# A change to a kernel

A Trainium2 kernel in raw Bass. Each change is traced through the code before it is run; then its result is given, and at the end why.

## The inputs

From the reference program:

~~~python
D_MODEL = 1024
BATCH = 1
SEQ = 512
DEPTH = 1
DEC_BATCH = 1
DEC_SEQ = 256
PAST_LEN = 128
A_HEADS = 4
A_HD = 64
A_VD = 2 * A_HD
A_ROT = A_HD // 4
A_THETA = 500000.0
Q_BLOCK = 128
R_HEADS = 4
R_DK = 64
R_DV = 2 * R_DK
R_CHUNK = 128
R_THETA = 10000.0
N_GROUPS = 4
EXPERTS_PER_GROUP = 8
N_EXPERTS = N_GROUPS * EXPERTS_PER_GROUP
TOP_K = 2
D_EXPERT = 512
EXPERT_BLOCK = 256
EPS = 1e-6
A_QK_W = A_HEADS * 2 * A_HD
A_V_W = A_HEADS * A_VD
R_QK_W = R_HEADS * R_DK
R_V_W = R_HEADS * R_DV
IN_WIDTHS = (A_QK_W, A_QK_W, A_V_W, R_QK_W, R_QK_W, R_V_W, R_V_W, D_MODEL, D_MODEL)
D_IN = sum(IN_WIDTHS)
kernel_name = 'hybrid_diffattn_retention_hmoe'
_drawn_inputs = setup_inputs
def setup_inputs(seed: int = 0) -> dict:
    key = jax.random.key(seed)
    ks = jax.random.split(key, 24)
    f32 = jnp.float32
    def nrm(k, shape, scale):
        return jax.random.normal(k, shape, f32) * scale
    base_decay = jnp.log(-jnp.log1p(-(2.0 ** (-5.0 - jnp.arange(R_HEADS, dtype=f32)))))
    return {
        'x_prompt': nrm(ks[0], (BATCH, SEQ, D_MODEL), 1.0),
        'x_sample': nrm(ks[1], (DEC_BATCH, DEC_SEQ, D_MODEL), 1.0),
        'attn_norm_g': 1.0 + nrm(ks[2], (DEPTH, D_MODEL), 0.02),
        'w_in': nrm(ks[3], (DEPTH, D_MODEL, D_IN), D_MODEL ** -0.5),
        'lam_q1': nrm(ks[4], (DEPTH, A_HD), 0.1),
        'lam_k1': nrm(ks[5], (DEPTH, A_HD), 0.1),
        'lam_q2': nrm(ks[6], (DEPTH, A_HD), 0.1),
        'lam_k2': nrm(ks[7], (DEPTH, A_HD), 0.1),
        'subln_g': 1.0 + nrm(ks[8], (DEPTH, A_VD), 0.02),
        'ret_decay_f': base_decay[None, :] + nrm(ks[9], (DEPTH, R_HEADS), 0.05),
        'ret_decay_b': base_decay[None, :] + nrm(ks[10], (DEPTH, R_HEADS), 0.05),
        'w_pa': nrm(ks[11], (DEPTH, A_V_W, D_MODEL), A_V_W ** -0.5),
        'w_pb': nrm(ks[12], (DEPTH, R_V_W, D_MODEL), R_V_W ** -0.5),
        'w_out': nrm(ks[13], (DEPTH, D_MODEL, D_MODEL), D_MODEL ** -0.5),
        'ffn_norm_g': 1.0 + nrm(ks[14], (DEPTH, D_MODEL), 0.02),
        'w_rg': nrm(ks[15], (DEPTH, D_MODEL, N_GROUPS), D_MODEL ** -0.5),
        'b_rg': nrm(ks[16], (DEPTH, N_GROUPS), 0.01),
        'w_re': nrm(ks[17], (DEPTH, N_GROUPS, D_MODEL, EXPERTS_PER_GROUP), D_MODEL ** -0.5),
        'b_re': nrm(ks[18], (DEPTH, N_GROUPS, EXPERTS_PER_GROUP), 0.01),
        'w1': nrm(ks[19], (DEPTH, N_EXPERTS, D_MODEL, D_EXPERT), D_MODEL ** -0.5),
        'w3': nrm(ks[20], (DEPTH, N_EXPERTS, D_MODEL, D_EXPERT), D_MODEL ** -0.5),
        'w2': nrm(ks[21], (DEPTH, N_EXPERTS, D_EXPERT, D_MODEL), D_EXPERT ** -0.5),
        'final_norm_g': 1.0 + nrm(ks[22], (D_MODEL,), 0.02),
    }
def setup_inputs(seed=0):
    import zlib
    import numpy as np
    out = dict(_drawn_inputs(seed))
    spreads = {}
    factors = {'subln_g': 2.948,
     'b_rg': 15.713,
     'b_re': 7.74,
     'final_norm_g': 22.544,
     'ffn_norm_g': 2.703}
    for name, (base, spread) in spreads.items():
        noise = np.random.default_rng([zlib.crc32(name.encode()), seed]).standard_normal(out[name].shape)
        drawn = base * np.exp(spread * noise) if base else spread * noise
        out[name] = jnp.asarray(drawn.astype(out[name].dtype))
    for name, factor in factors.items():
        out[name] = (out[name] * factor).astype(out[name].dtype)
    return out
~~~

## The kernel

This version passes the check below. Parts that the changes do not touch are left out, as marked.

~~~python
from contextlib import ExitStack
import concourse.bass as bass
from concourse import mybir
F32 = mybir.dt.float32
F32R = mybir.dt.float32r
I32 = mybir.dt.int32
U32 = mybir.dt.uint32
ALU = mybir.AluOpType
ACT = mybir.ActivationFunctionType
AX = mybir.AxisListType
P = 128
D = 1024
KC = D // P
# ... lines 14 to 32 left out
KB = 1024
RELW = 7 * P
PIECE = 2048
RAWS = 6
HLS = 4
ZP = 2 * NCH
PP = 8
PRE = ZP + PP
# ... lines 41 to 47 left out
    _c[_name] = (_n, _n + _w)
    _n += _w
NCST = _n
def constants():
    import numpy as np
    t = np.zeros((P, NCST), np.float32)
    def put(name, v):
        a, b = _c[name]
        t[:, a:b] = v
    i = np.arange(P)
    put("ident", np.eye(P))
    put("tri", (i[:, None] < i[None, :]).astype(np.float32))
    put("ones", 1.0)
    put("rel", np.arange(RELW)[None, :] - 3 * P - i[:, None])
    for rot, theta, cn, sn in ((16, 500000.0, "cosA", "sinA"), (64, 10000.0, "cosR", "sinR")):
        inv = np.float32(theta) ** (-np.arange(0, rot, 2, dtype=np.float32) / np.float32(rot))
        inv = inv.astype(np.float32)
        ang = (np.arange(512, dtype=np.float32)[:, None] * inv[None, :]).astype(np.float32)
        for f, n in ((np.cos, cn), (np.sin, sn)):
            v = f(ang.astype(np.float64)).astype(np.float32).reshape(4, P, rot // 2)
            put(n, v.transpose(1, 0, 2).reshape(P, -1))
    e = np.arange(NE)
    put("e128", e * CAP)
    put("grank", NG - np.arange(NG))
    put("erank", EPG - e % EPG)
    put("iota", np.arange(P))
    put("thr", CAP * np.arange(1, MAXB))
    put("quart", QR * np.arange(1, 4))
    put("tok", i[:, None] + P * np.arange(NT)[None, :])
    return t
def hybrid_layer(nc, A):
    ctx = ExitStack()
    base = (nc.sbuf_base + 63) // 64 * 64
    RAW_O, HL_O, D_O, E_O = 0, 48 * KB, 112 * KB, 160 * KB
# ... lines 82 to 87 stand in the diff
    xTl = at("xTl", D_O + 24 * KB, [P, KC, T], F32R)
    oTh = [at(f"oTh{b}", D_O + b * 12 * KB, [P, H, T], F32R) for b in range(2)]
    oTl = [at(f"oTl{b}", D_O + (2 + b) * 12 * KB, [P, H, T], F32R) for b in range(2)]
    mTh = [at(f"mTh{s}", D_O + s * 4 * KB, [P, KC, P], F32R) for s in range(2)]
    mTl = [at(f"mTl{s}", D_O + 8 * KB + s * 4 * KB, [P, KC, P], F32R) for s in range(2)]
    x2 = at("x2", D_O + 16 * KB, [P, NT, D])
    CST_O = E_O
    cst = at("cst", CST_O, [P, NCST])
    W_O = CST_O + (NCST * 4 + 63) // 64 * 64
    off = [W_O]
    def small(name, shape, dt=F32):
        n = 4
        for s in shape[1:]:
            n *= s
        t = at(name, off[0], shape, dt)
        off[0] += (n + 31) // 32 * 32
        return t
    gn1 = small("gn1", [P, KC])
    ssq = small("ssq", [P, 32])
    rstd = small("rstd", [P, 32])
    rs_a = small("rs_a", [P, 32])
    gsub = small("gsub", [P, 1])
    lamv = small("lamv", [P, 4])
    decay = small("decay", [P, 8])
    mx = small("mx", [P, 2, 2])
    nm = small("nm", [P, 2, 2])
    sume = small("sume", [P, 2, 2])
    rc = small("rc", [P, 2, 2])
    gates = small("gates", [P, 2, NT])
    slotf = small("slotf", [P, 2, NT])
    sloti = small("sloti", [P, 2, NT], U32)
    idxt = small("idxt", [P, NB + 1], I32)
    gq = small("gq", [P, 4, NT, NG])
    v6 = small("v6", [P, 9, NT])
# ... lines 122 to 127 left out
    F_O = off[0]
# ... lines 129 to 138 left out
    zqk = [at("zqk0", F_O, [P, 4, 1024]), at("zqk1", RAW_O, [P, 2, 1024])]
    zr = [at("zr0", F_O + 16 * KB, [P, 4, 512]), at("zr1", RAW_O + 8 * KB, [P, 2, 512])]
    zv = [at("zv0", HL_O + 24 * KB, [P, 4, 512]), at("zv1", RAW_O + 12 * KB, [P, 2, 512])]
    zvr = [at("zvr0", HL_O + 32 * KB, [P, 4, 512]), at("zvr1", RAW_O + 16 * KB, [P, 2, 512])]
    zgr = [at("zgr0", HL_O + 40 * KB, [P, 4, 512]), at("zgr1", RAW_O + 20 * KB, [P, 2, 512])]
# ... lines 144 to 147 left out
    wdec = at("wdec", RAW_O + 32 * KB, [P, H, RELW])
# ... lines 149 to 152 left out
    oun = [at("oun0", F_O + 20 * KB, [P, 4, 512]), at("oun1", RAW_O, [P, 2, 512])]
    yun = [at("yun0", F_O + 28 * KB, [P, 4, 512]), at("yun1", RAW_O + 4 * KB, [P, 2, 512])]
# ... lines 155 to 171 left out
    run = at("run", D_O + 7 * KB + 128, [P, 2, NE // 2 + NE])
    first = at("first", D_O + 7 * KB + 512, [P, NE])
    last_row = at("last_row", D_O + 7 * KB + 640, [P, NE])
    bt = at("bt", D_O + 8 * KB, [P, (MAXB - 1) * NE])
    sbf = at("sbf", D_O + 9 * KB + 640, [P, 2, 2, NT])
    Bt = at("Bt", D_O + 10 * KB, [P, 2 * NT, NB + 1])
    Rt = at("Rt", D_O + 12 * KB + 512, [P, NT, P])
    XT_O = D_O
    eTh = at("eTh", XT_O, [P, KC, P], F32R)
    eTl = at("eTl", XT_O + 4 * KB, [P, KC, P], F32R)
    hTh = at("hTh", XT_O + 8 * KB, [P, 4, P], F32R)
    hTl = at("hTl", XT_O + 10 * KB, [P, 4, P], F32R)
    sg = at("sg", XT_O + 12 * KB, [P, 512])
    hh = at("hh", XT_O + 14 * KB, [P, 512])
    xg = at("xg", XT_O + 40 * KB, [P, D])
    ystage = at("ystage", XT_O + 44 * KB, [P, D])
    ehi = whi + [at(f"whi{s}", F_O + s % 4 * 8 * KB, [P, PIECE], F32R) for s in (4, 5)]
    elo = wlo + [at(f"wlo{s}", F_O + (2 + s % 4) * 8 * KB, [P, PIECE], F32R) for s in (4, 5)]
    ya = [[at(f"ya{t}{k}", RAW_O + (2 * t + k) * 4 * KB, [P, D]) for k in range(2)] for t in range(NT)]
    gf = at("gf", HL_O, [P, D])
    yo = [at(f"yo{t}", HL_O + (1 + t) * 4 * KB, [P, D]) for t in range(NT)]
    fj = [at(f"fj{s}", HL_O + (7 + s) * 4 * KB, [P, D]) for s in range(2)]
    ps = [ctx.enter_context(nc.psum_tensor(f"ps{i}", [P, 512], F32)) for i in range(8)]
    def C(name):
        a, b = _c[name]
        return cst[:, a:b]
    ident = C("ident")
    z_d = nc.dram_tensor("z_scratch", [T, D_IN], F32, kind="Internal").ap()
    xn_d = nc.dram_tensor("xn_scratch", [T, D], F32, kind="Internal").ap()
    y_d = nc.dram_tensor("y_scratch", [NB * CAP, D], F32, kind="Internal").ap()
    def sem(name):
        return ctx.enter_context(nc.semaphore(name))
    with ctx:
        s_cst = sem("s_cst")
# ... lines 206 to 211 stand in the diff
        s_pe = sem("s_pe")
        s_sq = sem("s_sq")
        s_dv = sem("s_dv")
        s_rstd1 = sem("s_rstd1")
        s_xs = sem("s_xs")
        s_nT = sem("s_nT")
        s_nth = sem("s_nth")
        s_ntc = sem("s_ntc")
        s_ntl = sem("s_ntl")
        s_zmm = sem("s_zmm")
        s_zev = sem("s_zev")
        s_zst = [sem(f"s_zst{s}") for s in range(4)]
        s_zlq = [sem(f"s_zlq{s}") for s in range(2)]
        s_zlv = [sem(f"s_zlv{s}") for s in range(2)]
        s_decay = sem("s_decay")
        s_lame = sem("s_lame")
        s_warg = sem("s_warg")
        s_wexp = sem("s_wexp")
        s_gsub = sem("s_gsub")
        s_rotv = sem("s_rotv")
        s_rotp = sem("s_rotp")
        s_pl = sem("s_pl")
        s_osq = sem("s_osq")
        s_sg = sem("s_sg")
        s_silu = sem("s_silu")
        s_rstd2 = sem("s_rstd2")
        s_ony = sem("s_ony")
        s_qT = sem("s_qT")
        s_qTc = sem("s_qTc")
        s_sc = sem("s_sc")
        s_sc0 = sem("s_sc0")
        s_mx = sem("s_mx")
        s_ex = sem("s_ex")
        s_a = sem("s_a")
# ... lines 246 to 318 left out
        e_w = {"w1": A["w1"][0].rearrange("e (p c) f -> e p (c f)", c=KC),
               "w3": A["w3"][0].rearrange("e (p c) f -> e p (c f)", c=KC),
               "w2": A["w2"][0].rearrange("e (p c) n -> e p (c n)", c=4)}
# ... lines 322 to 324 left out
        def rest_done(eng, e, j):
            if j == 1:
                eng.wait_ge(s_lo1, e + 1)
            else:
                eng.wait_ge(s_lo, 5 * e + (PRE + j + (j == 0)))
        def expert_of(eng, b):
            return eng.value_load(served[0:1, bass.ds(b, 1)], min_val=0, max_val=NE)
# ... lines 332 to 334 left out
        def rotary(eng, link, v, half, cs, sn, tmp):
# ... lines 336 to 343 left out
            eng.tensor_tensor(x1, r[0], r[1], ALU.subtract)
            link(eng.tensor_tensor(x2_, r[2], r[3], ALU.add))
        @block.sync
        def _(sp):
# ... lines 348 to 356 left out
            def z_piece(i, j):
                c = bass.ds(i * 1024 + (j // 2) * 512, 512)
                sp.dma_start(raw[j][:, :].rearrange("p (c n) -> p c n", n=512),
                             w_in[:, 4 * (j % 2):4 * (j % 2) + 4, c]).then_inc(s_raw[j], 16)
# ... lines 361 to 367 left out
            def z_pieces(i):
                for j in range(4):
                    sp.wait_ge(s_lo, 4 * i + (j - 3))
# ... lines 371 to 386 left out
            sp.wait_ge(s_lo, ZP)
# ... lines 388 to 392 left out
            def p_piece(p):
                slot = (3 + p) % RAWS
                dst = raw[slot][:, :].rearrange("p (c n) -> p c n", n=512)
                if p < 4:
                    src = w_pab[p % 2][:, :, (p // 2) * 512:(p // 2) * 512 + 512]
                else:
                    q = p - 4
                    src = w_out[:, 4 * (q % 2):4 * (q % 2) + 4, (q // 2) * 512:(q // 2) * 512 + 512]
                sp.dma_start(dst, src).then_inc(s_raw[slot], 16)
# ... lines 402 to 409 left out
                sp.wait_ge(s_zst[k], 16 * NCH * NT // 4)
            sp.wait_ge(s_rm, 24)
            p_piece(1)
            p_piece(2)
            sp.wait_ge(s_oTl, 8)
            gate_half(0)
            gate_half(1)
            sp.wait_ge(s_ry, 24)
            sp.wait_ge(s_o, 24)
            sp.wait_ge(s_silu, 2)
            p_piece(4)
            p_piece(5)
            gate_half(2)
            sp.wait_ge(s_oT, 16)
            p_piece(3)
            for k in range(3, 2 * NT):
                gate_half(k)
                if k in (4, 6):
                    p = 4 + k // 2
                    sp.wait_ge(s_lo, ZP + p - 5)
                    p_piece(p)
            sp.wait_ge(s_mgd, 2 * NT)
            sp.wait_ge(s_ys, 16 * NZ)
            sp.dma_start(g2[:, :], A["ffn_norm_g"].partition_broadcast(P)[:, 0, :]).then_inc(s_rp, 16)
            sp.dma_start(wrt[:, :, 0:NG], A["w_rg"][0].rearrange("(p c) g -> p c g", c=KC)).then_inc(s_rp, 16)
            for g in range(NG):
                sp.dma_start(wrt[:, :, NG + g * EPG:NG + (g + 1) * EPG],
                             A["w_re"][0, g].rearrange("(p c) e -> p c e", c=KC)).then_inc(s_rp, 16)
            sp.dma_start(brt[:, 0:NG], A["b_rg"].partition_broadcast(P)[:, 0, :]).then_inc(s_rp, 16)
            sp.dma_start(brt[:, NG:NG + NE],
                         A["b_re"].rearrange("a g e -> a (g e)").partition_broadcast(P)[:, 0, :]).then_inc(s_rp, 16)
            for t in range(NT):
                if t == 0:
                    sp.wait_ge(s_mgd, 2 * NT)
                else:
# ... lines 445 to 455 stand in the diff
                e_pieces(e)
            sp.wait_ge(s_md, 1)
            sp.dma_start(gf[:, :], A["final_norm_g"].rearrange("(a n) -> a n", a=1).partition_broadcast(P)[:, 0, :]).then_inc(s_gf, 16)
            for t in (0, 1, 3, 4, 2, 5):
                if t < 3:
                    sp.wait_ge(s_yf, t + 1)
                else:
                    sp.wait_ge(s_yl, t - 2)
                sp.dma_start(o_tiles[t], yo[t][:, :]).then_inc(s_out, 16)
            sp.wait_ge(s_out, 16 * NT)
        @block.tensor
        def _(pe):
            def split_mm(out, ah, al, bh, bl, first, last):
                pe.matmul(out, ah, bh, start=first, stop=False)
                pe.matmul(out, ah, bl, start=False, stop=False)
                return pe.matmul(out, al, bh, start=False, stop=last)
            def input_columns(t):
                pe.wait_ge(s_xs, t + 1)
                for j in range(2):
                    n = 2 * t + j
                    if n >= 4:
                        pe.wait_ge(s_ntc, n - 3)
                    for c in range(4):
                        mm = pe.transpose(ps[4 + n % 4][:, c * P:(c + 1) * P],
                                          xin[:, t, 4 * j + c::KC], ident)
                    mm.then_inc(s_nT, 1)
            pe.wait_ge(s_cst, 16)
            input_columns(0)
            input_columns(1)
            def z_chunk(i, m):
                for t in range(NT):
                    if isinstance(i, int) and m == 0:
                        pe.wait_ge(s_nth, 2 * t + 2)
                        pe.wait_ge(s_ntl, 2 * t + 2)
                    bank = ps[(6 * m + t) % 4]
# ... lines 491 to 493 left out
                    for j in range(2):
                        s = 2 * m + j
                        if t == 0:
                            pe.wait_ge(s_lo, 4 * i + (s + 1))
# ... lines 498 to 512 left out
            def to_columns(s):
                for g in range(12):
# ... lines 515 to 519 left out
                    for t in range(SEQ_NT[s]):
                        src = zqk[s][:, t, g * P:(g + 1) * P] if g < 8 else zr[s][:, t, (g - 8) * P:(g - 7) * P]
                        mm = pe.transpose(ps[4 + 2 * (g % 2)][:, t * P:(t + 1) * P], src, ident)
# ... lines 523 to 541 left out
            def attend(s, i0):
                nt = SEQ_NT[s]
                S = nt * P
# ... lines 545 to 617 left out
            for n in range(4 * NT):
# ... lines 619 to 627 left out
                if t == 0:
                    pe.wait_ge(s_lo, ZP + m + 1)
# ... lines 630 to 662 left out
            for t in range(NT):
# ... lines 664 to 666 left out
                for n in range(2):
                    if t >= 1:
                        pe.wait_ge(s_x2, 2 * t + n - 1)
                    for j in range(2):
                        p = 2 * n + j
                        if t == 0:
                            pe.wait_ge(s_lo, ZP + 4 + p + 1)
# ... lines 674 to 711 left out
            def e_block(b, last):
                e = expert_of(pe, b)
                pe.wait_ge(s_eTl, 2 * b + 2)
                for m in range(2):
                    for j in range(2):
                        q = 2 * m + j
                        rest_done(pe, e, q)
                        for k in range(4):
                            c = 4 * j + k
                            mm = split_mm(ps[m][:, :], eTh[:, c, :], eTl[:, c, :],
                                          ehi[q][:, k * 512:(k + 1) * 512], elo[q][:, k * 512:(k + 1) * 512],
# ... lines 723 to 736 left out
                for j in range(2):
                    q = 4 + j
                    rest_done(pe, e, q)
                    parts = [(k, n, slice(k * D + n * 512, k * D + n * 512 + 512)) for k in range(2) for n in range(2)]
                    for k, n, w in parts:
                        c = 2 * j + k
                        pe.matmul(ps[6 + n][:, :], hTh[:, c, :], ehi[q][:, w], start=(c == 0), stop=False)
                        pe.matmul(ps[6 + n][:, :], hTh[:, c, :], elo[q][:, w], start=False, stop=False)
                    if j == 0:
                        pe.wait_ge(s_hTl, b + 1)
                    for k, n, w in parts:
                        c = 2 * j + k
                        mm = pe.matmul(ps[6 + n][:, :], hTl[:, c, :], ehi[q][:, w], start=False, stop=(c == 3))
# ... lines 750 to 754 left out
            pe.sem_inc(s_h1, 2)
            pe.sem_inc(s_hT, 1)
            pe.sem_inc(s_y, 1)
# ... lines 758 to 761 left out
        def _(act):
            def hi_piece(slot_raw, use, slot, freed=None):
                act.wait_ge(s_raw[slot_raw], 16 * use)
                if freed is not None:
                    act.wait_ge(*freed)
                act.activation(ehi[slot][:, :], raw[slot_raw][:, :], ACT.Copy).then_inc(s_hi, 1)
# ... lines 768 to 777 left out
            def input_hi(t):
                for n in (2 * t, 2 * t + 1):
                    act.wait_ge(s_ntc, n + 1)
                    act.activation(xTh[:, 4 * (n % 2):4 * (n % 2) + 4, t * P:(t + 1) * P],
                                   junk[:, (n % 2) * 512:(n % 2 + 1) * 512].rearrange("p (c k) -> p c k", k=P),
                                   ACT.Copy).then_inc(s_nth, 1)
# ... lines 784 to 787 left out
            hi_piece(0, 1, 0)
# ... lines 789 to 791 left out
            hi_piece(1, 1, 1)
# ... lines 793 to 804 left out
            def z_out(i, m, t):
# ... lines 806 to 810 left out
                act.activation(zst[k][:, :], ps[k][:, :], ACT.Copy).then_inc(s_zev, 1)
            def z_step(i, last=False):
                first = isinstance(i, int) and i == 0
                for m in range(2):
                    for t in range(NT):
                        z_out(i, m, t)
                        if t in (0, 2):
                            j = t // 2
                            if m == 0:
                                hi_piece(2 + j, i + 1, 2 + j,
                                         None if first else (s_zmm, 12 * i) if j else (s_pe, 2 * i))
                            elif not last:
                                hi_piece(j, i + 2, j, (s_zmm, 12 * i + 6) if j else (s_pe, 2 * i + 1))
# ... lines 824 to 830 left out
            def columns_out(s):
                S = SEQ_NT[s] * P
                for g in range(12):
# ... lines 834 to 837 left out
                    act.activation(dst, ps[4 + 2 * (g % 2)][:, 0:S], ACT.Copy).then_inc(s_qTc, 1)
            n_sq = [0]
            def square(src, col):
# ... lines 841 to 844 left out
                act.activation(sqj[:, q % 4, :], src, ACT.Square, accum_out=ssq[:, col:col + 1]).then_inc(s_osq, 1)
            def attend(s, i0):
                nt = SEQ_NT[s]
                S = nt * P
                i1 = i0 + H * nt
                def exps(n):
# ... lines 851 to 853 left out
                    for c in range(2):
                        src = ps[2 * (n % 2) + c][:, 0:S] if s == 0 else ps[n % 2][:, c * S:(c + 1) * S]
                        e = act.activation(prob[n % 2][:, c, 0:S], src, ACT.Exp,
# ... lines 857 to 868 left out
                for n in range(i0, i1):
# ... lines 870 to 882 left out
                    act.activation(attT[n % 2][:, 0:S], ps[4][:, 0:S], ACT.Copy).then_inc(s_aTc, 1)
                    if s == 1 and n > i0:
                        columns_hi(0, n - i0 - 1)
                    if s == 1 and n == i0 + 4:
                        act.wait_ge(s_o, 16)
                        act.wait_ge(s_ry, 16)
                        hi_piece(3, 6, P_HI[0])
# ... lines 890 to 896 left out
                    v = oun[s][:, t, h * VD:(h + 1) * VD]
                    o = act.mul(v, v, rstd[:, 4 * t + h:4 * t + h + 1])
                o.then_inc(s_on, 1)
            def columns_hi(s, q):
                b, h = q // H, q % H
                act.wait_ge(s_oT, 8 * s + q + 1)
                cols = slice(SEQ_T0[s] * P, (SEQ_T0[s] + SEQ_NT[s]) * P)
                act.activation(oTh[b][:, h, cols], ps[O_BANK[s][h]][:, 0:SEQ_NT[s] * P], ACT.Copy,
                               scale=gsub[:, 0:1] if b == 0 else 1.0).then_inc(s_oTh, 1)
            columns_out(0)
            attend(0, 0)
            columns_out(1)
            attend(1, 16)
            columns_hi(0, 7)
            def gate(k):
                act.wait_ge(s_gl[k % 2], 16 * (k // 2 + 1))
                act.activation(gat[k % 2][:, :, :], gat[k % 2][:, :, :], ACT.Sigmoid).then_inc(s_sgm, 1)
            def merge_hi(p):
                hi_piece((3 + p) % RAWS, (6, 1, 1, 6, 6, 6, 7, 2)[p], P_HI[p % 4],
                         (s_gs, (p // 2 - 1) * 2 * NT - (p + 1) % 2) if p >= 4 else None)
            act.wait_ge(s_o, 24)
            act.wait_ge(s_ry, 24)
            merge_hi(1)
            for h in range(H):
                normalise(1, h)
            gate(0)
            gate(1)
            for q in range(2 * H):
                columns_hi(1, q)
            merge_hi(2)
            gate(2)
            gate(3)
            merge_hi(3)
            for k in range(4, 2 * NT):
                gate(k)
# ... lines 932 to 939 stand in the diff
                    act.wait_ge(s_mT, n + 1)
                    if t >= 2:
                        act.wait_ge(s_w, 2 * (t - 1))
                    act.activation(mTh[t % 2][:, 4 * j:4 * j + 4, :].rearrange("p c k -> p (c k)"),
                                   ps[4 + n % 2][:, :], ACT.Copy).then_inc(s_mTh, 1)
            def route_copy(t):
                for j in range(2):
                    act.wait_ge(s_rTm, 2 * t + j + 1)
                    if t >= 1:
                        act.wait_ge(s_lg, t)
                    act.activation(rT[:, 4 * j:4 * j + 4, :].rearrange("p c k -> p (c k)"),
                                   ps[j][:, :], ACT.Copy).then_inc(s_rTc, 1)
            merged_hi(0)
            merge_hi(6)
            merge_hi(7)
            for t in range(NT):
                if t + 1 < NT:
                    merged_hi(t + 1)
                if t >= 1:
                    route_copy(t - 1)
                act.wait_ge(s_x2, 2 * t + 2)
                if t >= 2:
                    act.wait_ge(s_rst[t % 2], 16 * (t // 2))
                    act.wait_ge(s_rTm, 2 * (t - 1))
                act.activation(rrow[t % 2][:, :], x2[:, t, :], ACT.Square, accum_out=ssq[:, t:t + 1]).then_inc(s_sq2, 1)
            route_copy(NT - 1)
            for j in range(6):
                e_hi0(j)
            act.wait_ge(s_re, 1)
            act.activation(gq[:, 1, :, :], gq[:, 0, :, :], ACT.Exp).then_inc(s_re, 1)
            act.activation(v6[:, 3, :], v6[:, 2, :], ACT.Exp).then_inc(s_re, 1)
            act.wait_ge(s_nb, 1)
            nb = act.value_load(nbi[0:1, 0:1], min_val=NE, max_val=NB)
            def x_hi(n, j):
                act.wait_ge(s_eT, n * 2 + (j + 1))
                act.activation(eTh[:, 4 * j:4 * j + 4, :].rearrange("p c k -> p (c k)"), ps[2 + j][:, :],
                               ACT.Copy).then_inc(s_eTh, 1)
# ... lines 977 to 983 stand in the diff
                    e, e1 = expert_of(act, b), expert_of(act, b + 1)
                def next_pieces(js):
                    if not last:
                        with act.If(e1 > e):
                            for j in js:
                                e_hi(b + 1, e1, j)
                next_pieces((0,))
                act.wait_ge(s_h1, 2 * b + 3)
                act.wait_ge(s_h, b + 1)
                act.activation(sg[:, :], ps[0][:, :], ACT.Sigmoid).then_inc(s_sgm, 1)
                next_pieces((1,))
                act.wait_ge(s_hT, b + 2)
                act.wait_ge(s_y, b + 1)
                act.activation(hTh[:, :, :].rearrange("p c k -> p (c k)"), ps[4][:, :], ACT.Copy).then_inc(s_hTh, 1)
                if not last:
                    x_hi(b + 1, 0)
                    x_hi(b + 1, 1)
                next_pieces((2, 3, 4))
                act.wait_ge(s_y, b + 2)
                act.wait_ge(s_ys, 16 * b + 16 * NZ)
                for n in range(2):
                    act.activation(ystage[:, n * 512:(n + 1) * 512], ps[6 + n][:, :], ACT.Copy).then_inc(s_yc, 1)
                next_pieces((5,))
            x_hi(0, 0)
            x_hi(0, 1)
            act.sem_inc(s_yc, 2)
            with act.Fori(0, nb - 1) as b:
                e_block(b, last=False)
            e_block(nb - 1, last=True)
            for t in range(NT):
                act.wait_ge(s_c2, t + 1)
                if t >= 2:
                    act.wait_ge(s_sq3, t - 1)
                act.activation(fj[t % 2][:, :], x2[:, t, :], ACT.Square, accum_out=ssq[:, t:t + 1]).then_inc(s_sq3, 1)
# ... lines 1018 to 1021 left out
        def _(dve):
# ... lines 1023 to 1027 left out
            def lo_piece(slot_raw, slot, q, slot_hi=None):
                dve.wait_ge(s_hi, q)
                hi = ehi[slot if slot_hi is None else slot_hi]
                dve.tensor_tensor(elo[slot][:, :], raw[slot_raw][:, :], hi[:, :].bitcast(F32),
                                  ALU.subtract).then_inc(s_lo, 1)
# ... lines 1033 to 1046 left out
            dve.sem_inc(s_lame, 1)
            dve.wait_ge(s_lame, 2)
            link(dve.tensor_tensor(lamv[:, 0:1], lamv[:, 3:4], lamv[:, 2:3], ALU.subtract))
            link(dve.tensor_scalar(lamv[:, 0:1], lamv[:, 0:1], -LAM_INIT, None, ALU.add))
            link(dve.tensor_scalar(gsub[:, :], gsub[:, :], 1.0 - LAM_INIT, None, ALU.mult))
            dve.sem_inc(s_gsub, 1)
# ... lines 1053 to 1059 left out
            dve.sem_inc(s_rstd1, 1)
# ... lines 1061 to 1070 left out
            def input_columns(t):
                input_gain(2 * t)
                input_gain(2 * t + 1)
                for n in (2 * t, 2 * t + 1):
                    dve.wait_ge(s_nth, n + 1)
                    sl = (slice(None), slice(4 * (n % 2), 4 * (n % 2) + 4), slice(t * P, (t + 1) * P))
                    dve.tensor_tensor(xTl[sl], half_columns(n), xTh[sl].bitcast(F32), ALU.subtract).then_inc(s_ntl, 1)
            lo_piece(0, 0, 1)
            input_columns(0)
            lo_piece(1, 1, 2)
# ... lines 1081 to 1083 left out
            dve.sem_inc(s_rstd1, 1)
            for t in range(2, NT):
                input_columns(t)
            for j in range(2, 4):
                lo_piece(j, j, j + 1)
            def z_lo(i):
                for j in range(4):
                    lo_piece(j, j, 4 * i + (j + 1))
# ... lines 1092 to 1095 left out
            dve.sem_inc(s_warg, 1)
# ... lines 1097 to 1107 left out
            dve.sem_inc(s_rotv, 1)
            def attend(s, i0):
                nt = SEQ_NT[s]
                S = nt * P
# ... lines 1112 to 1169 left out
            def norms(s):
# ... lines 1171 to 1173 left out
                dve.sem_inc(s_rstd2, 1)
# ... lines 1175 to 1185 left out
            def columns_lo(s, q):
# ... lines 1187 to 1189 left out
                dve.scalar_tensor_tensor(out=oTl[b][:, h, cols], in0=ps[O_BANK[s][h]][:, 0:SEQ_NT[s] * P],
                                         scalar=gsub[:, 0:1] if b == 0 else 1.0,
                                         in1=oTh[b][:, h, cols].bitcast(F32),
                                         op0=ALU.mult, op1=ALU.subtract).then_inc(s_oTl, 1)
            def merge_lo(p):
                lo_piece((3 + p) % RAWS, P_LO[p % 4], ZP + p + 1, P_HI[p % 4])
# ... lines 1196 to 1204 left out
            dve.wait_ge(s_lo, ZP + 1)
# ... lines 1206 to 1233 left out
            def merged_lo(t):
                for j in range(2):
                    n = 2 * t + j
                    dve.wait_ge(s_mTh, n + 1)
                    dve.tensor_tensor(mTl[t % 2][:, 4 * j:4 * j + 4, :].rearrange("p c k -> p (c k)"),
                                      ps[4 + n % 2][:, :],
                                      mTh[t % 2][:, 4 * j:4 * j + 4, :].rearrange("p c k -> p (c k)").bitcast(F32),
                                      ALU.subtract).then_inc(s_mTl, 1)
# ... lines 1242 to 1263 left out
            def choose(a, b):
# ... lines 1265 to 1273 left out
                link(dve.tensor_tensor(g[:, 0, :, :], grp, b4(v[:, 0, :]), ALU.subtract))
# ... lines 1275 to 1299 left out
            dve.sem_inc(s_Ab, 1)
            link(dve.memset(run[:, :, :], 0.0))
            link(dve.tensor_tensor(v6[:, 2, :], v6[:, 6, :], v6[:, 5, :], ALU.subtract))
            dve.sem_inc(s_re, 1)
# ... lines 1304 to 1316 left out
            link(dve.tensor_tensor(first[:, :], incl, nov[:, :], ALU.subtract))
# ... lines 1318 to 1330 left out
            link(dve.scalar_tensor_tensor(out=last_row[:, :], in0=here.to_broadcast([P, NE]), scalar=float(CAP),
                                          in1=first[:, :], op0=ALU.mult, op1=ALU.subtract))
            link(dve.tensor_scalar(t2[:, 0, :], last_row[:, :], 0.0, None, ALU.is_ge))
            link(dve.tensor_reduce(bcol[:, 2:3], t2[:, 0, :], AX.X, ALU.add))
            link(dve.tensor_scalar(bcol[:, 0:1], bcol[:, 2:3], -1.0, None, ALU.add))
            link(dve.tensor_tensor(last_row[:, :], cnt, last_row[:, :], ALU.subtract))
            link(dve.scalar_tensor_tensor(out=t2[:, 1, :], in0=C("e128"), scalar=1.0 / CAP, in1=bcol[:, 0:1].to_broadcast([P, NE]),
                                          op0=ALU.mult, op1=ALU.is_equal))
            link(dve.tensor_tensor(t2[:, 1, :], t2[:, 1, :], last_row[:, :], ALU.mult))
            link(dve.tensor_reduce(bcol[:, 3:4], t2[:, 1, :], AX.X, ALU.add))
            link(dve.tensor_tensor(bcol[:, 4:7], bcol[:, 3:4].to_broadcast([P, 3]), C("quart"), ALU.is_gt))
            link(dve.tensor_reduce(bcol[:, 1:2], bcol[:, 4:7], AX.X, ALU.add))
            dve.sem_inc(s_bc, 1)
            for q in range(2 * NT):
                k, t = q // NT, q % NT
                if q >= NT:
                    dve.wait_ge(s_tbm, q - NT + 1)
                dve.tensor_scalar(Rt[:, t, :], C("iota"), sbf[:, 1, k, t:t + 1], None, ALU.is_equal)
                dve.tensor_scalar(Bt[:, q, :], C("iota")[:, 0:NB + 1], sbf[:, 0, k, t:t + 1],
                                  C("tok")[:, t:t + 1], ALU.is_equal, ALU.mult).then_inc(s_tb, 1)
            link(dve.tensor_scalar(nbi[:, 0:1], run[0:1, a, Z0 + NE - 1:Z0 + NE], float(NE), None, ALU.add))
            dve.wait_ge(s_br, 1)
            dve.tensor_copy(served[:, :], ps[5][0:1, 0:NB + 1])
            link(dve.tensor_copy(quarters[:, :], ps[5][0:1, P:P + NB + 1]))
            dve.wait_ge(s_tbm, 2 * NT)
            link(dve.tensor_copy(idxt[:, :], ps[4][:, 0:NB + 1]))
            dve.sem_inc(s_nb, 1)
            dve.wait_ge(s_re, 3)
            link(dve.tensor_reduce(v6[:, 7, :], gq[:, 1, :, :], AX.X, ALU.add))
            link(dve.tensor_scalar(v6[:, 8, :], v6[:, 3, :], 1.0, None, ALU.add))
            link(dve.tensor_tensor(v6[:, 7, :], v6[:, 7, :], v6[:, 8, :], ALU.mult))
            link(dve.reciprocal(gates[:, 0, :], v6[:, 7, :]))
            link(dve.tensor_tensor(gates[:, 1, :], gates[:, 0, :], v6[:, 3, :], ALU.mult))
            nb = dve.value_load(nbi[0:1, 0:1], min_val=NE, max_val=NB)
            def x_lo(n, j):
                dve.wait_ge(s_eTh, n * 2 + (j + 1))
                dve.tensor_tensor(eTl[:, 4 * j:4 * j + 4, :].rearrange("p c k -> p (c k)"), ps[2 + j][:, :],
                                  eTh[:, 4 * j:4 * j + 4, :].rearrange("p c k -> p (c k)").bitcast(F32),
                                  ALU.subtract).then_inc(s_eTl, 1)
            def e_lo(e, j):
                lo_piece(j, j, 6 * e + (PRE + j + 1))
            def e_block(b, last):
                if not last:
                    e, e1 = expert_of(dve, b), expert_of(dve, b + 1)
                    with dve.If(e1 > e):
                        e_lo(e1, 0)
                dve.wait_ge(s_sgm, b + (2 * NT + 1))
                dve.wait_ge(s_hT, b + 1)
                dve.tensor_tensor(hh[:, :], ps[0][:, :], sg[:, :], ALU.mult).then_inc(s_h13, 1)
                dve.wait_ge(s_h13, b + 1)
                dve.wait_ge(s_h1, 2 * b + 4)
                dve.tensor_tensor(hh[:, :], ps[1][:, :], hh[:, :], ALU.mult).then_inc(s_h, 1)
                dve.wait_ge(s_hTh, b + 1)
                dve.tensor_tensor(hTl[:, :, :].rearrange("p c k -> p (c k)"), ps[4][:, :],
                                  hTh[:, :, :].rearrange("p c k -> p (c k)").bitcast(F32),
                                  ALU.subtract).then_inc(s_hTl, 1)
                if not last:
                    x_lo(b + 1, 0)
                    x_lo(b + 1, 1)
                    with dve.If(e1 > e):
                        for j in (2, 3, 4, 5):
                            e_lo(e1, j)
            dve.wait_ge(s_lo, PRE + 3)
            dve.wait_ge(s_rst[0], 16 * NT // 2)
            for j in range(4, 6):
                e_lo(0, j)
            x_lo(0, 0)
            x_lo(0, 1)
            dve.sem_inc(s_h, 1)
            with dve.Fori(0, nb - 1) as b:
                e_block(b, last=False)
            e_block(nb - 1, last=True)
            def last_norm(a, b):
                dve.wait_ge(s_sq3, b)
                rsqrt(a, b, D, link)
                dve.sem_inc(s_rstd3, 1)
            for t in range(NT):
                dve.wait_ge(s_g1[t], 32)
# ... lines 1409 to 1420 left out
        def _(pool):
            def z_store(i, u):
                pool.wait_ge(s_zev, 12 * i + (u + 1))
                pool.dma_start(z_d[(u % 6) * P:(u % 6 + 1) * P, bass.ds(i * 1024 + (u // 6) * 512, 512)],
                               zst[u % 4][:, :]).then_inc(s_zst[u % 4], 16)
            with pool.Fori(0, NCH // 2) as i:
                for u in range(12):
                    z_store(i, u)
            n_link = [0]
            def link(ins):
                n_link[0] += 1
                ins.then_inc(s_pl, 1)
                pool.wait_ge(s_pl, n_link[0])
            def rotary_r(s, t):
                for k in range(2):
                    rotary(pool, link, zr[s][:, t, k * 256:(k + 1) * 256].rearrange("p (g d) -> p g d", d=HD), 32,
                           C("cosR")[:, t * 32:(t + 1) * 32], C("sinR")[:, t * 32:(t + 1) * 32], rt_p)
            def silu_steps(s):
                pool.wait_ge(s_sg, s + 1)
                pool.tensor_tensor(silu[s][:, :, :], silu[s][:, :, :], zgr[s][:, :, :], ALU.mult).then_inc(s_silu, 1)
            silu_steps(0)
            pool.wait_ge(s_zlq[1], 32)
            pool.wait_ge(s_warg, 1)
            for t in range(2):
                rotary(pool, link, zqk[1][:, t, :].rearrange("p (g d) -> p g d", d=HD), 8,
                       C("cosA")[:, t * 8:(t + 1) * 8], C("sinA")[:, t * 8:(t + 1) * 8], rt_p)
                rotary_r(1, t)
            pool.sem_inc(s_rotp, 1)
            silu_steps(1)
            pool.memset(zrow[:, :], 0.0).then_inc(s_zr, 1)
            pool.wait_ge(s_zr, 1)
            by_quarter = y_d.rearrange("(e q r) n -> q e (r n)", q=4, r=QR)
            for q, e0, e1 in ZEROS:
                pool.dma_start(by_quarter[q, e0:e1].rearrange("e (p c) -> p e c", c=256),
                               zrow[:, :].unsqueeze(1).to_broadcast([P, e1 - e0, 256])).then_inc(s_ys, 16)
            pool.wait_ge(s_hi, ZP + 1)
            pool.tensor_tensor(elo[P_LO[0]][:, :], raw[3][:, :], ehi[P_HI[0]][:, :].bitcast(F32),
                               ALU.subtract).then_inc(s_lo, 1)
            for t in range(NT):
                pool.wait_ge(s_rr, t + 1)
                pool.dma_start(xn_d[t * P:(t + 1) * P, :], rrow[t % 2][:, :]).then_inc(s_rst[t % 2], 16)
            for j in range(4):
                pool.wait_ge(s_hi, PRE + j + 1)
                pool.tensor_tensor(elo[j][:, :], raw[j][:, :], ehi[j][:, :].bitcast(F32),
                                   ALU.subtract).then_inc(s_lo1 if j == 1 else s_lo, 1)
            for k in range(2):
                pool.wait_ge(s_rst[k], 16 * NT // 2)
            pool.wait_ge(s_nb, 1)
            nb = pool.value_load(nbi[0:1, 0:1], min_val=NE, max_val=NB)
            def rows_in(n):
                pool.indirect_dma_start(out=xg[0:n, :], out_offset=None, in_=xn_d,
                                        in_offset=bass.IndirectOffsetOnAxis(ap=idxb[0:n, 0:1], axis=0)).then_inc(s_gx, 16)
            def gather(b):
                pool.tensor_copy(idxb[:, :], idxt[:, bass.ds(b, 1)]).then_inc(s_ic, 1)
                pool.wait_ge(s_ic, b + 1)
                pool.sem_inc(s_idx, 1)
                if isinstance(b, int) and b == 0:
                    rows_in(CAP)
                else:
                    q = pool.value_load(quarters[0:1, bass.ds(b, 1)], min_val=0, max_val=3)
                    for k in range(4):
                        with pool.If(q == k):
                            rows_in((k + 1) * QR)
            def store(b):
                pool.wait_ge(s_yc, 2 * b + 4)
                q = pool.value_load(quarters[0:1, bass.ds(b, 1)], min_val=0, max_val=3)
                for k in range(4):
                    n = (k + 1) * QR
                    with pool.If(q == k):
                        pool.dma_start(y_d[bass.ds(b * CAP, n), :], ystage[0:n, :]).then_inc(s_ys, 16)
            gather(0)
            pool.wait_ge(s_eT, 2)
            gather(1)
            with pool.Fori(0, nb - 1) as b:
                e, e1 = expert_of(pool, b), expert_of(pool, b + 1)
                with pool.If(e1 > e):
                    pool.wait_ge(s_hi, 6 * e1 + (PRE + 2))
                    pool.tensor_tensor(elo[1][:, :], raw[1][:, :], ehi[1][:, :].bitcast(F32),
                                       ALU.subtract).then_inc(s_lo1, 1)
                pool.wait_ge(s_eT, 2 * b + 4)
                gather(b + 2)
                store(b)
            store(nb - 1)
            pool.wait_ge(s_ys, 16 * nb + 16 * NZ)
            pool.wait_ge(s_gx, 16 * nb + 16)
            pool.sem_inc(s_md, 1)
            for t in range(NT):
                for k in range(2):
                    pool.indirect_dma_start(out=ya[t][k][:, :], out_offset=None, in_=y_d,
                                            in_offset=bass.IndirectOffsetOnAxis(ap=sloti[:, k, t:t + 1], axis=0)
                                            ).then_inc(s_g1[t], 16)
            pool.wait_ge(s_gf, 16)
            for t in range(3):
                pool.wait_ge(s_ym, t + 1)
                pool.tensor_tensor(yo[t][:, :], yo[t][:, :], gf[:, :], ALU.mult).then_inc(s_yf, 1)
_INS = ['x_prompt', 'x_sample', 'attn_norm_g', 'w_in', 'lam_q1', 'lam_k1', 'lam_q2', 'lam_k2', 'subln_g',
        'ret_decay_f', 'ret_decay_b', 'w_pa', 'w_pb', 'w_out', 'ffn_norm_g', 'w_rg', 'b_rg', 'w_re', 'b_re',
        'w1', 'w3', 'w2', 'final_norm_g']
_OUTS = [('y_prompt', (1, 512, D)), ('y_sample', (1, 256, D))]
def kernel(**inputs):
    import numpy as _np
    import concourse.bacc as _bacc
    from concourse import mybir as _mybir
    from concourse.bass_utils import run_bass_kernel_spmd as _run
    nc = _bacc.Bacc("TRN2", target_bir_lowering=False, num_devices=1)
    arrays, aps = {}, {}
    for name in _INS + ["consts"]:
        a = constants() if name == "consts" else _np.ascontiguousarray(inputs[name])
        arrays[f"in_{name}"] = a
        aps[name] = nc.dram_tensor(f"in_{name}", a.shape, _mybir.dt.from_np(a.dtype), kind="ExternalInput").ap()
    for name, shape in _OUTS:
        aps[name] = nc.dram_tensor(f"out_{name}", shape, _mybir.dt.float32, kind="ExternalOutput").ap()
    hybrid_layer(nc, aps)
    r = _run(nc, [arrays], core_ids=[0])
    return tuple(r.results[0][f"out_{name}"] for name, _ in _OUTS)
~~~

## The check

Each version is built for the chip and then run in the instruction-level simulator with its race detector on. The run must end, and the outputs must be finite and agree with the reference within bounds. A version can fail by a data race, a semaphore race, a deadlock, NaN or inf, wrong values, a read of memory that it has not written, or a refusal by the build. The simulator fills memory that was never written with NaN and refuses most reads of bytes that still belong to an earlier tile.

## Change 1, to the kernel above

~~~diff
--- before.py
+++ after.py
@@ -82,6 +82,7 @@
     def at(name, off, shape, dt=F32):
         return nc.alloc_sbuf_tensor_at(name, shape, dt, offset=base + off)
     raw = [at(f"raw{s}", RAW_O + s * 8 * KB, [P, PIECE]) for s in range(RAWS)]
+    pair = [at(f"pair{k}", RAW_O + k * 16 * KB, [P, 2 * PIECE]) for k in range(3)]
     whi = [at(f"whi{s}", HL_O + s * 8 * KB, [P, PIECE], F32R) for s in range(HLS)]
     wlo = [at(f"wlo{s}", HL_O + (HLS + s) * 8 * KB, [P, PIECE], F32R) for s in range(HLS)]
     xTh = at("xTh", D_O, [P, KC, T], F32R)
@@ -206,6 +207,8 @@
         s_par = sem("s_par")
         s_x = [sem(f"s_xt{t}") for t in range(NT)]
         s_raw = [sem(f"s_raw{s}") for s in range(RAWS)]
+        s_first = sem("s_first")
+        s_pair = [sem(f"s_pair{k}") for k in range(3)]
         s_hi = sem("s_hi")
         s_lo = sem("s_lo")
         s_lo1 = sem("s_lo1")
@@ -445,11 +448,13 @@
                     sp.wait_ge(s_x2, 2 * t)
                 sp.dma_start(xres[:, :], x_tiles[t]).then_inc(s_xr, 16)
             def e_pieces(e):
-                for j in range(6):
+                for k in range(3):
                     if not isinstance(e, int):
-                        rest_done(sp, e - 1, j)
-                    src = e_w[("w1", "w3", "w2")[j // 2]][bass.ds(e, 1), :, (j % 2) * PIECE:(j % 2 + 1) * PIECE]
-                    sp.dma_start(raw[j][:, :], src[0]).then_inc(s_raw[j], 16)
+                        if k == 0:
+                            rest_done(sp, e - 1, 0)
+                            sp.sem_inc(s_first, 1)
+                        rest_done(sp, e - 1, 2 * k + 1)
+                    sp.dma_start(pair[k][:, :], e_w[("w1", "w3", "w2")[k]][bass.ds(e, 1)][0]).then_inc(s_pair[k], 16)
             sp.wait_ge(s_lo, PRE)
             e_pieces(0)
             with sp.Fori(1, NE) as e:
@@ -932,8 +937,11 @@
                 if k == NT + 1:
                     merge_hi(4)
                     merge_hi(5)
+            def e_piece_hi(e, j):
+                act.wait_ge(s_pair[j // 2], 16 * e + 16)
+                act.activation(ehi[j][:, :], raw[j][:, :], ACT.Copy).then_inc(s_hi, 1)
             def e_hi0(j):
-                hi_piece(j, (7, 7, 7, 8, 3, 2)[j], j)
+                e_piece_hi(0, j)
             def merged_hi(t):
                 for j in range(2):
                     n = 2 * t + j
@@ -977,7 +985,8 @@
             def e_hi(b, e, j):
                 freed = ((s_pe, 3 * b + NCH), (s_h1, 2 * b + 1), (s_pe, 3 * b + (NCH + 1)),
                          (s_h1, 2 * b + 2), (s_pe, 3 * b + (NCH + 2)), (s_y, b + 1))[j]
-                hi_piece(j, e + (7, 7, 7, 8, 3, 2)[j], j, freed)
+                act.wait_ge(*freed)
+                e_piece_hi(e, j)
             def e_block(b, last):
                 act.activation(sdum[:, :], cst[:, 0:1], ACT.Sigmoid)
                 if not last:
~~~

### Trace

1. The diff, hunk by hunk.
- Hunk 1 adds `pair[k]`, shape [128, 4096] fp32, at `RAW_O + k * 16 * KB`, aliasing `raw[2k]` and `raw[2k+1]`.
- Hunk 2 adds semaphores `s_first` and `s_pair[0..2]`.
- Hunk 3 turns six DMAs per expert into three, into `pair[k]`, counted on `s_pair[k]`; the waits become `rest_done(e-1, 0)`, `sem_inc(s_first)`, then `rest_done(e-1, 2k+1)`.
- Hunk 4 adds `e_piece_hi`, waiting on `s_pair[j // 2] >= 16e+16` and reading `raw[j]`; `e_hi0` uses it.
- Hunk 5 makes `e_hi` wait on `freed`, then call `e_piece_hi`.

2. Bytes and shapes. `raw[s]` is 2048 × 4 = 8 KiB at offset 8s KiB. `pair[0]` covers 0-16 KiB (raw 0, 1), `pair[1]` 16-32 (raw 2, 3), `pair[2]` 32-48 (raw 4, 5), ending at `HL_O` = 48 KiB. No space is added. The source row of w1 and w3 is `c f` = 8 × 512 = 4096; of w2 it is 4 × 1024 = 4096. Columns 0-2047 land in raw[2k] and 2048-4095 in raw[2k+1], which equals the old slice `(j % 2) * PIECE`. Both sides are fp32, so SP issues a plain copy with 128 rows of 16 KiB. Values are unchanged.

3. Are the aliased bytes written before they are read under the name `raw`? All six `raw` names were already written by `z_piece` and `p_piece` (slots `(3 + p) % 6` for p = 0..7 reach every slot). The new writes go through `pair`, and reads stay on `raw`. Both come from `alloc_sbuf_tensor_at` at fixed addresses. Other tensors (`zqk1`, `wdec`, `oun1`) sit on these bytes too, but they are read under their own names after their own writes. A write under one name read under another is new; whether the simulator's ownership check objects is taken up in step 9.

4. Counts on `s_lo` and `s_lo1` in the expert phase. After the projections `s_lo` = PRE. For expert 0, Pool does j = 0, 2, 3 on `s_lo` (PRE+1..3) and j = 1 on `s_lo1`; DVE waits `s_lo >= PRE + 3`, then does j = 4, 5 (PRE+4, PRE+5). For e ≥ 1, DVE does j = 0, then 2, 3, 4, 5; Pool does j = 1. `rest_done` gives 5e+PRE+1 for j = 0, 5e+PRE+j for j = 2..5, and `s_lo1 >= e+1` for j = 1. These match: five `s_lo` increments per expert.

5. Write-after-read for each pair, e ≥ 1.
- k = 0: waits j = 0 (`s_lo >= 5(e-1)+PRE+1`) and j = 1 (`s_lo1 >= e`). Both halves are covered explicitly. ACT's reads of raw[0], raw[1] precede these through `s_hi`.
- k = 1: waits only j = 3, `s_lo >= 5(e-1)+PRE+3`. Is raw[2] free? The semaphore can reach that value only after three increments of expert e-1, namely those of j = 0, 2 and 3, each attached by `then_inc` to the reading instruction itself. Could a later increment fill the count? For e-1 = 0, DVE's j = 4 is held by `dve.wait_ge(s_lo, PRE + 3)`. For e-1 ≥ 1 all come from DVE, whose queue the Trainium skill, "PSUM — Partial Sum Buffer", states to be strict FIFO; each `lo_piece` also waits on its own `s_hi` value. The value 5(e-1)+PRE+3 is the same one the old j = 3 wait used, and it includes the j = 2 increment.
- k = 2: waits j = 5, `s_lo >= 5e+PRE`, the full total for expert e-1, so j = 4 is included.
Numbers: e = 1 waits PRE+1, lo1 1, PRE+3, PRE+5; e = 16 waits PRE+76, 16, PRE+78, PRE+80; e = 31 waits PRE+151, 31, PRE+153, PRE+155.

6. Expert 0's DMAs. They follow `sp.wait_ge(s_lo, PRE)`, which counts every projection `lo_piece`, and each of those follows its ACT copy. The bytes written are the same 48 KiB as before, behind the same wait.

7. Read-after-write and `s_pair`. ACT waits 16e+16: e = 0 gives 16, e = 1 gives 32, e = 31 gives 512. Could two DMAs share the count in flight, which the Trainium skill, "DMA: Bandwidth & Descriptors", warns lets a wait pass early? DMA e on `s_pair[k]` is issued only after `rest_done(e-1, 2k+1)`, which follows ACT's copy of that piece, which follows ACT's wait at 16e. So one DMA per semaphore is in flight. ACT waits twice on the same value (j = 2k and 2k+1); the second wait precedes the copy whose `lo` releases the next DMA, so the next increment is ordered after both waits. DVE and Pool read raw[j] after `s_hi`, hence after the DMA. The removed `s_raw` counts (7, 7, 7, 8, 3, 2) have no other printed user in this phase.

8. Deadlock. In block b with e1 > e, ACT's `next_pieces((0,))` needs pair[0] of e1, which needs lo of pieces 0 and 1 of e. Those were issued in the earlier transition block: DVE's `e_lo(e, 0)` and Pool's `elo[1]`, which waits `s_hi >= 6e+PRE+2`, met by ACT's `next_pieces((1,))` of that block. For expert 0, Pool does both before its loop. Pieces 2-5 of e1 need `s_lo` totals from e, produced at the end of DVE's earlier block. None of SP's waits for these pieces reaches forward into the current block. That every expert is served once in order rests on left-out lines, and the counts per expert are as before. `freed` is a tuple for every j, so the unconditional `act.wait_ge(*freed)` equals the old path.

`s_first` is incremented by SP 31 times and nobody waits on it; it sits between two waits and touches no memory. Four more semaphores: the full list is left out.

9. Ownership of aliased bytes. After expert 0's DMA the last writer of the 48 KiB is `pair`, and ACT reads `raw[j]`. The check refuses a read of bytes that belong to an earlier tile; here the bytes belong to a later-allocated alias, written just before and ordered by `s_pair`. The kernel uses no pool tiles, and the Trainium skill does not say how fixed-address aliases are tracked. The later `ya` tensors on this region are written by their gathers before being read. No printed line forces a refusal, but this remains open.

10. Weighing. Values, counts, write-after-read and progress all close. The riskiest new access is the DMA into `pair[1]` overwriting raw[2] with no wait of its own, closed by `rest_done(sp, e - 1, 2 * k + 1)`, whose count includes piece 2. The possible fault met first would be the read of `raw[0]` after a write through `pair[0]`, as stale ownership; it is possible, not shown. The forecast is a pass.

Verdict before the run: it passes the check (chance of passing: 62 in 100).

### Result

The version read memory that it had not written, or went out of bounds.

~~~text
RuntimeError: Attempt to read data for sbuf tensor raw0_49 (id: 6) accessed memory that's potentially conflicting with
  - pair0_55 (line 83, 
~~~

## Trying a fix

The message, cut after `(line 83, `, refuses a read of `raw0` (id 6) on bytes that conflict with `pair0`; line 83 is the first line of the allocation of that name, not of the read. Steps 9 and 10 raised this fault as possible and left it open. `e_pieces(0)` writes the first 16 KiB through `pair[0]`, then `e_piece_hi(0, 0)` waits for `s_pair[0]` and reads `raw[0]`. The order is sound; the name is stale, and the change's DMA destination set this off. The repair must read the new bytes through the tensor that wrote them. Going back to writes through `raw` would split each DMA again. The same slip stands in DVE's `e_lo`, Pool's loop over `elo[j]`, and Pool's `elo[1]` in the block loop.

~~~diff
--- before.py
+++ after.py
@@ -84,4 +84,5 @@
     raw = [at(f"raw{s}", RAW_O + s * 8 * KB, [P, PIECE]) for s in range(RAWS)]
     pair = [at(f"pair{k}", RAW_O + k * 16 * KB, [P, 2 * PIECE]) for k in range(3)]
+    eraw = [pair[j // 2][:, (j % 2) * PIECE:(j % 2 + 1) * PIECE] for j in range(6)]
     whi = [at(f"whi{s}", HL_O + s * 8 * KB, [P, PIECE], F32R) for s in range(HLS)]
     wlo = [at(f"wlo{s}", HL_O + (HLS + s) * 8 * KB, [P, PIECE], F32R) for s in range(HLS)]
@@ -940,5 +941,5 @@
             def e_piece_hi(e, j):
                 act.wait_ge(s_pair[j // 2], 16 * e + 16)
-                act.activation(ehi[j][:, :], raw[j][:, :], ACT.Copy).then_inc(s_hi, 1)
+                act.activation(ehi[j][:, :], eraw[j], ACT.Copy).then_inc(s_hi, 1)
             def e_hi0(j):
                 e_piece_hi(0, j)
@@ -1378,5 +1379,7 @@
                                   ALU.subtract).then_inc(s_eTl, 1)
             def e_lo(e, j):
-                lo_piece(j, j, 6 * e + (PRE + j + 1))
+                dve.wait_ge(s_hi, 6 * e + (PRE + j + 1))
+                dve.tensor_tensor(elo[j][:, :], eraw[j], ehi[j][:, :].bitcast(F32),
+                                  ALU.subtract).then_inc(s_lo, 1)
             def e_block(b, last):
                 if not last:
@@ -1471,5 +1474,5 @@
             for j in range(4):
                 pool.wait_ge(s_hi, PRE + j + 1)
-                pool.tensor_tensor(elo[j][:, :], raw[j][:, :], ehi[j][:, :].bitcast(F32),
+                pool.tensor_tensor(elo[j][:, :], eraw[j], ehi[j][:, :].bitcast(F32),
                                    ALU.subtract).then_inc(s_lo1 if j == 1 else s_lo, 1)
             for k in range(2):
@@ -1505,5 +1508,5 @@
                 with pool.If(e1 > e):
                     pool.wait_ge(s_hi, 6 * e1 + (PRE + 2))
-                    pool.tensor_tensor(elo[1][:, :], raw[1][:, :], ehi[1][:, :].bitcast(F32),
+                    pool.tensor_tensor(elo[1][:, :], eraw[1], ehi[1][:, :].bitcast(F32),
                                        ALU.subtract).then_inc(s_lo1, 1)
                 pool.wait_ge(s_eT, 2 * b + 4)
~~~

Every printed expert-phase read of these 48 KiB now uses `pair`, the tensor its DMA wrote, at the same bytes: columns 0-2047 for even `j` and 2048-4095 for odd `j`. Waits, increments and space are unchanged, so the counts on `s_lo`, `s_lo1` and `s_pair` stay as traced. The main risk is a race that the early refusal hid, such as the DMA into `pair[1]`, or a read under `raw` in a left-out line. Both look unlikely, so a pass is forecast. Chance of passing: 87 in 100.

The patched version passed the check.

The pass confirms that renaming the reads ends the refusal; the patched version was not run on a chip. Bytes, waits and increments are unchanged, so the patch quiets the check and gives up nothing of the three DMAs. No run tested the DVE and Pool hunks alone. Line 83 is `return nc.alloc_sbuf_tensor_at(` inside `at`, the allocation call that `pair0` shares with every tensor made through `at`.

## Why change 1 failed

The rule comes from the check and the message: most reads under one tensor's name of bytes last written under another's are refused. Before the change, `sp.dma_start(raw[j][:, :], src[0])` wrote under the name that was read.

Only the checker objects: the offsets coincide, the read follows `s_pair >= 16`, and the Trainium skill, "DMA: Bandwidth & Descriptors", states that the full increment of 16 means all data has landed.

The trace in hindsight. Step 9 stood at the fault and let it go: "here the bytes belong to a later-allocated alias, written just before and ordered by `s_pair`", and "No printed line forces a refusal". It assumed that ownership follows allocation order, or that a semaphore settles it; it follows the name of the last writer.

Step 3 held the evidence. It noted that the other tensors on these bytes are "read under their own names after their own writes" and that "A write under one name read under another is new". Its remark that the `raw` names "were already written" proves nothing, because the `pair` DMA overwrites them before the read. The diff removed the only expert-phase write to `raw[j]` and kept every read.

Step 10 named this read as merely possible. The counts of steps 2, 4, 5 and 7 recount correctly, and the access it called riskiest, `pair[1]` behind `rest_done(sp, e - 1, 2 * k + 1)`, stands unchanged in the patched version.

To carry over. When a change adds an SBUF tensor at a fixed offset over existing tensors and moves a write to the new name, list every reader of those bytes on every engine and check that each reads under the name that wrote last. The simulator refused the old name here although the addresses matched and a semaphore ordered the read.
